# A change to a kernel

A Trainium2 kernel in raw Bass. Each change is traced through the code before it is run; then its result is given, and at the end why.

## The inputs

From the reference program:

~~~python
D_MODEL = 1024
BATCH = 1
SEQ = 256
DEPTH = 1
MEM_TOKENS = 256
EPS = 1e-6
MLA_HEADS = 8
MLA_NOPE = 64
MLA_ROPE = 32
MLA_V = 64
MLA_Q_RANK = 256
MLA_KV_RANK = 128
ROPE_BASE = 10000.0
Q_BLOCK = 128
HY_WIDTH = D_MODEL - MLA_HEADS * MLA_V
HY_ORDER = 2
HY_DIRS = 2
HY_BANDS = 16
HY_EMB = 1 + 2 * HY_BANDS
HY_FFN = 64
HY_TARGET = 1e-2
HY_FAST_PCT = 0.3
HY_SLOW_PCT = 1.5
OFF_Q = 0
OFF_KV = OFF_Q + MLA_Q_RANK
OFF_KR = OFF_KV + MLA_KV_RANK
OFF_HY = OFF_KR + MLA_ROPE
IN_COLS = OFF_HY + 3 * HY_WIDTH
MEM_HEADS = 4
MEM_HEAD_DIM = D_MODEL // MEM_HEADS
N_GROUPS = 4
EXPERTS_PER_GROUP = 8
TOP_K_IN_GROUP = 2
D_EXPERT = 256
D_MIX = D_MODEL
D_LRU = D_MIX // 2
D_ATTN = D_MIX - D_LRU
N_LRU_BLOCKS = 8
LRU_BLOCK = D_LRU // N_LRU_BLOCKS
CONV_WIDTH = 4
LRU_C = 8.0
N_HEADS = 8
HEAD_DIM = D_ATTN // N_HEADS
MOBA_BLOCK = 256
MOBA_TOPK = 3
Q_CHUNK = 32
REL_BUCKETS = 32
REL_MAX_DIST = 128
N_EXPERTS = N_GROUPS * EXPERTS_PER_GROUP
EXPERT_TOPK = 2
MOE_ROWS = 128
N_MOD = 6
def setup_inputs(seed=0):
    out = dict(first_inputs(seed))
    for name, value in second_inputs(seed + 1).items():
        if name != "x":
            out[name + "_2"] = value
    return out
def setup_inputs(seed=0):
    import zlib
    import numpy as np
    out = dict(_drawn_inputs(seed))
    spreads = {}
    factors = {'q_norm_g': 2.975,
     'hy_freq': 5.737,
     'attn_out_g': 3.166,
     'hy_out_g': 2.954,
     'cross_norm_g': 8.0,
     'mem_norm_g': 5.685,
     'ffn_norm_g': 3.702,
     'b_route_group': 7.656,
     'b_route_expert': 4.25,
     'final_norm_g': 20.798,
     'b_ada_2': 3.617,
     'conv_b_2': 8.0,
     'w_gate_a_2': 3.259,
     'b_gate_a_2': 64.0,
     'b_gate_x_2': 23.312,
     'rel_bias_2': 2.814,
     'norm_lru_g_2': 94.589,
     'norm_attn_g_2': 79.118,
     'ln1_b_2': 2.69,
     'b_router_group_2': 38.42,
     'b_router_expert_2': 60.756,
     'ln2_b_2': 2.76}
    for name, (base, spread) in spreads.items():
        noise = np.random.default_rng([zlib.crc32(name.encode()), seed]).standard_normal(out[name].shape)
        drawn = base * np.exp(spread * noise) if base else spread * noise
        out[name] = __import__('jax').numpy.asarray(drawn.astype(out[name].dtype))
    for name, factor in factors.items():
        out[name] = (out[name] * factor).astype(out[name].dtype)
    return out
~~~

## The kernel

This version passes the check below. Parts that the changes do not touch are left out, as marked.

~~~python
import itertools
from contextlib import ExitStack
import concourse.bass as bass
import numpy as np
from concourse import mybir
F32 = mybir.dt.float32
F32R = mybir.dt.float32r
I32 = mybir.dt.int32
ALU = mybir.AluOpType
ACT = mybir.ActivationFunctionType
AXX = mybir.AxisListType.X
P = 128
S = 256
D = 1024
KD = D // P
TT = S // P
H1, NOPE, ROPE, VD = 8, 64, 32, 64
# ... lines 18 to 22 left out
XH, XHD = 4, 256
G, EPG = 4, 8
NE = G * EPG
FE = 256
NPAIR = 2 * S
WIN = {1: 32, 2: 64}
PAD = 64
SORTED = NPAIR + PAD
NX = {b: NPAIR // w for b, w in WIN.items()}
XSTART, XEXPERT, XRANK, XCOUNT = {1: NE, 2: NE - 1}, {1: NE + 16, 2: 2 * NE - 1}, {1: NE + 40, 2: 2 * NE + 7}, {1: NE + 32, 2: 2 * NE + 15}
XORDER, TURNED = NE, 8
RING = 4
# ... lines 35 to 38 left out
BUCKETS, MAX_DIST = 32, 128
# ... lines 40 to 63 left out
def _tables():
# ... lines 65 to 74 left out
    put("iota", np.tile(np.arange(NPAIR), (P, 1)))
# ... lines 76 to 90 left out
    scale = (NOPE + ROPE) ** -0.5
# ... lines 92 to 123 left out
    onehot = np.zeros((P, 2 * S), f)
    onehot[bucket, np.arange(2 * S)] = 1
    return t, dft, filt, feat, onehot
UNITS = [("filt", 2048 + 2048 + 512 + 64 + 256 + 64 + 64), ("lat", KD * LAT), ("hy0", KD * HW), ("hy1", KD * HW), ("hy2", KD * HW),
# ... lines 128 to 137 left out
FEAT = S + 2 * FFN
# ... lines 139 to 154 left out
EXPERT = {1: (6, 7, 5, 0), 2: (4, 5, 6, 7)}
# ... lines 156 to 164 stand in the diff
           ("ga", 2, (5, 6)), ("gx", 2, (7, 0)), ("ak", 2, (1, 2)), ("g1r", 2, (3, 4))]
# ... lines 166 to 189 left out
ADA_SETS = {_i: _s for _s in ((0, 7), (7, 9), (9, 10), (10, 12)) for _i in range(*_s)}
# ... lines 191 to 204 left out
NORMS = [(_t, 2) for _t in ("xn_x", "xn_m", "ao_n", "z_n", "xn_c", "xn_r1", "xn_u", "xn_r2")]
def upto(order, tag, t=None):
    n = 0
    for name, w in order:
        if name == tag:
            return n + (w if t is None else t + 1)
        n += w
    raise KeyError(tag)
def two_blocks(nc, A, out):
    ctx = ExitStack()
    with ctx:
# ... lines 216 to 218 left out
        def sem(name):
            if name not in made:
                made[name] = ctx.enter_context(nc.semaphore(name))
            return made[name]
        tab = sb("tab", [P, NTAB])
        col = sb("col", [P, NCOL])
        X = sb("X", [P, TT, D])
        ROW = sb("ROW", [P, TT * D])
# ... lines 227 to 244 left out
        bias_rows = nc.dram_tensor("bias_rows", (H1, 2 * S), F32, kind="Internal").ap()
        def three(ap, a):
            return ap.rearrange("p (a b) -> p a b", a=a)
        HT = three(HTf[:, :], KD)
        XN = three(XNf[:, :], TT)
        def T(name, rows=P):
            return tab[0:rows, TAB_AT[name]:TAB_AT[name] + dict(TABS)[name]]
        def C(name, k=0, w=1, rows=P):
            return col[0:rows, COL_AT[name] + k:COL_AT[name] + k + w]
        ident, ones, stack = T("ident"), T("ones"), T("stack")
# ... lines 255 to 259 left out
        def area(at, n):
            assert at + n <= AR
            return arena[:, at:at + n]
# ... lines 263 to 295 left out
        xsT, behind = three(area(0, KD * SORTED), KD), three(area(KD * SORTED + NPAIR + 2048, 2048), 4)
        at = 2 * KD * SORTED
        gu_sb = area(at, 512)
        expert_at = at
        def expert_tiles(b):
            w = WIN[b]
            return (w, area(expert_at + 512, 4 * w), area(expert_at + 768, 2 * w), three(area(expert_at + 3328, 2 * w), 2),
                    area(expert_at + 2048, 2 * KD * w).rearrange("p (i k w) -> p i k w", i=2, k=KD))
# ... lines 304 to 307 left out
        sel = three(area(at + 3584, 1024), TT)
        y_high, y_low, y_gated = area(at + 1024, 512), area(at + 1536, 512), area(KD * SORTED + NPAIR, 512)
        onto = {1: three(area(at + 2560, 512), 2), 2: three(area(KD * SORTED, 512), 2)}
        listed, listed_x = [area(at + 3072 + 64 * q, 64).rearrange("p (e c) -> p e c", c=2) for q in range(2)]
# ... lines 312 to 325 stand in the diff
            assert route_at + used["route"] <= AR
# ... lines 327 to 339 left out
        def take(pe, stage, j=0):
            b, use = place(stage, j)
            assert use == taken[b], (stage, j, taken)
            taken[b] += 1
            if use:
                pe.wait_ge(sem(f"bank_free{b}"), use)
            return bank[b]
        def full(last, stage, j=0):
            last.then_inc(sem(f"bank_full{place(stage, j)[0]}"), 1)
        def got(eng, stage, j=0):
            b, use = place(stage, j)
            eng.wait_ge(sem(f"bank_full{b}"), use + 1)
            return bank[b]
        def free(last, stage, j=0):
            last.then_inc(sem(f"bank_free{place(stage, j)[0]}"), 1)
        def ready(eng, stage, j=0):
            b, use = place(stage, j)
            eng.wait_ge(sem(f"bank_free{b}"), use + 1)
        def expert_banks(b):
            return [bank[i] for i in EXPERT[b]]
# ... lines 360 to 383 left out
        def R(ap):
            return bass.AP(rounded[ap.tensor.name], ap.offset, ap.ap)
# ... lines 386 to 432 left out
        gmx, gex, gsum, pgrp = route(2), three(route(8), TT), route(2), route(2)
# ... lines 434 to 436 left out
        m1, m2, i1, i2, ex2 = [route(2) for _ in range(5)]
        w_both = route(4)
        w1, w2 = w_both[:, 0:2], w_both[:, 2:4]
# ... lines 440 to 445 left out
        counts, starts, nx, xincl, xex = [route(32) for _ in range(5)]
# ... lines 447 to 458 stand in the diff
        block = ctx.enter_context(nc.Block())
        W_MOE = [A["experts"], A["experts_2"]]
        @block.sync
        def _(sp):
# ... lines 463 to 465 left out
            def experts(b):
                base = MOE_AT[b]
                w = W_MOE[b]
                if b == 0:
                    sp.wait_ge(sem("skip_z"), TT * ORDER)
                    for j in range(2):
# ... lines 472 to 483 stand in the diff
                                 ).then_inc(sem(f"outside{n % 2}"), 16)
# ... lines 485 to 490 stand in the diff
                    filled("cnt2")
                    beside_ring(2, 1)
# ... lines 493 to 507 stand in the diff
                    return w[bass.ds(e, 1)].rearrange("a p f -> p (a f)")
                for e in range(RING + ways, first):
# ... lines 510 to 542 left out
            at = dict(UNITS)["filt"] - FEAT
# ... lines 544 to 572 left out
        def _(pe):
            mm, tr = nc.tensor.matmul, nc.tensor.transpose
            def occupy(stage, j, n, w=ident, x=T("iota")[:, 0:256]):
                b, use = place(stage, j)
                if use:
                    pe.wait_ge(sem(f"bank_free{b}"), use)
                for _ in range(n):
                    mm(bank[b][:, 0:256], w, x, start=True, stop=True)
# ... lines 581 to 583 left out
                    pe.wait_ge(sem("normed"), upto(NORMS, ready_sem, t))
# ... lines 585 to 818 left out
                        pe.wait_ge(sem("normed"), upto(NORMS, "ao_n" if j < 2 else "z_n", t))
# ... lines 820 to 870 left out
            def moe(b):
# ... lines 872 to 884 left out
                full(last, f"rt{b}")
# ... lines 886 to 892 stand in the diff
                if b == 2:
                    pe.wait_ge(sem("diag2"), 2)
                def start_sum(js):
                    for j in js:
                        acc[j] = take(pe, f"sct{b}", j)
# ... lines 898 to 904 stand in the diff
                    mm(out, T("tri"), M12, start=True, stop=False)
# ... lines 906 to 916 left out
# ... lines 917 to 954 stand in the diff
                    if b == 2:
                        for k in range(KD):
                            for g in range(2):
                                last = mm(gu_bank[g * wide:(g + 1) * wide, 0:256], xw[:, k, :],
                                          w[k // 4][:, k % 4, g * 256:(g + 1) * 256], start=k == 0, stop=k == KD - 1)
# ... lines 960 to 966 stand in the diff
                    for c in range(4 if b == 1 else 2):
                        last = tr(guT_bank[:, c * P:(c + 1) * P], gu_sb[:, c * P:(c + 1) * P], ident)
                    return last
# ... lines 970 to 1002 left out
                ways = 3 - b
# ... lines 1004 to 1007 left out
                def beside_ring(e):
                    return e - RING + 2 * (b - 1) if isinstance(e, int) and RING <= e < RING + ways else None
                def gate_arrived(e, r):
                    n = beside_ring(e)
                    if n is not None:
                        pe.wait_ge(sem(f"outside{n % 2}"), 48 * b)
                        return outside[n][0]
                    q = rung(e, r)
                    i = base + r - ways * in_turn(e)
                    pe.wait_ge(sem(f"slot_full{slot(base + q)}"), (e - r) * (16 // RING) + 16 * (i // RING + 1))
                    return halves(ring[:, slot(base + q), :])
# ... lines 1019 to 1027 left out
                def step(e, r, first=()):
                    if 1 not in first:
# ... lines 1030 to 1032 left out
                        gu_T().then_inc(sem(f"guT_done{b}"), 1)
# ... lines 1034 to 1051 stand in the diff
                        gu_T().then_inc(sem(f"guT_done{b}"), 1)
# ... lines 1053 to 1056 left out
                        down(down_arrived(e - 1, (r - 1) % RING)).then_inc(sem(f"down_done{b}"), 1)
# ... lines 1058 to 1063 stand in the diff
                    for r in range(RING):
# ... lines 1065 to 1069 left out
                pe.wait_ge(sem(f"hb{b}"), last_step + 1)
                down(down_arrived(last_step, last_step % RING), hb_x[b], list_bank).then_inc(sem(f"down_done{b}"), 1)
                pe.wait_ge(sem(f"y_low{b}"), last_step)
                to_tokens(0).then_inc(sem(f"to_tokens{b}"), 1)
                with pe.If(n > 0):
# ... lines 1075 to 1089 stand in the diff
                        to_tokens(0).then_inc(sem(f"to_tokens{b}"), 1)
# ... lines 1091 to 1213 left out
        def _(act):
            A_ = nc.scalar.activation
            steps = [0]
            def link(ins):
                steps[0] += 1
                ins.then_inc(sem("act_step"), 1)
                act.wait_ge(sem("act_step"), steps[0])
# ... lines 1221 to 1454 left out
                half_squares("mo", 0, t, ssq_r)
# ... lines 1456 to 1486 stand in the diff
                def gate_silu():
# ... lines 1488 to 1490 left out
                def silu(e):
                    act.wait_ge(sem("gsum1" if b == 1 else "guT_done2"), e + 1)
                    gate_silu().then_inc(sem(f"silu{b}"), 1)
                def evac_gu(e, first=False):
                    act.wait_ge(sem(f"gu_done{b}"), e + 1)
# ... lines 1496 to 1509 left out
                for e in range(RING):
# ... lines 1511 to 1532 stand in the diff
                act.wait_ge(sem("routed"), 2 * b - 1)
# ... lines 1534 to 1536 left out
                if b == 1:
                    act.wait_ge(sem("cur1"), NE)
                    act.wait_ge(sem("down_done1"), NE)
                    A_(R(y_last), list_bank[:, :], ACT.Copy, scale=cur[:, 1, 1:2]).then_inc(sem("y_high1"), 1)
                if b == 2:
                    act.wait_ge(sem("y_gated2"), NE)
# ... lines 1543 to 1551 stand in the diff
                        else:
# ... lines 1553 to 1570 left out
            act.wait_ge(sem("bias_out"), 16)
# ... lines 1572 to 1612 left out
            A_(th[:, :, :], th[:, :, :], ACT.Sqrt).then_inc(sem("mult"), 1)
# ... lines 1614 to 1702 left out
        def _(dve):
# ... lines 1704 to 1706 left out
            def link(ins):
                steps[0] += 1
                ins.then_inc(sem("dve_step"), 1)
                dve.wait_ge(sem("dve_step"), steps[0])
# ... lines 1711 to 1717 left out
                    V.tensor_scalar(dst(t), src(t), rstd[:, t:t + 1], None, ALU.mult).then_inc(sem("normed"), 1)
# ... lines 1719 to 1997 left out
                    V.tensor_scalar(XN[:, t, :], X[:, t, :], rstd[:, t:t + 1], None, ALU.mult).then_inc(sem("normed"), 1)
# ... lines 1999 to 2051 left out
            def window(e, i, table=0, top=NPAIR):
                return dve.value_load(tabi[0:1, bass.ds(table + e, 1)] if not isinstance(e, int)
                                      else tabi[0:1, table + e:table + e + 1], min_val=0, max_val=top)
            def moe(b):
                if b == 1:
                    scaled("r", dev_r, rstd_r, "xn_r1")
                    gain, shift = (lambda k: C("ffn_norm_g", k)), None
# ... lines 2059 to 2071 stand in the diff
                lg = three(ps[:, 0:128], TT)[:, :, 0:G + NE]
# ... lines 2073 to 2103 left out
                free(of_tokens(got(dve, f"cnt{b}")), f"cnt{b}")
# ... lines 2105 to 2136 stand in the diff
                    if k == KD - 1:
                        sorted_part(k, ps, slice(0, WIN[b])).then_inc(sem("pad"), 1)
                    free(sorted_part(k, ps, slice(WIN[b] if k == KD - 1 else 0, NPAIR)), f"gx{b}", k)
                if b == 2:
                    sorted_out(1)
                rank_of_slot(b, iota[:, 0:WIN[b]]).then_inc(sem("lists"), 1)
                if b == 1:
                    ready(dve, "adac8")
                    ready(dve, "adac9")
# ... lines 2146 to 2166 stand in the diff
                def to_slots(e, i, first=False, lists=listed, column=None):
# ... lines 2168 to 2189 left out
                gu_bank, guT_bank, d_bank, list_bank = expert_banks(b)
                def gate_sum():
                    return V.reduce_sum(three(gu_sum, 4),
                                        guT_bank[:, :].rearrange("p (c g w) -> p c w g", c=4, g=P // wide), AXX)
# ... lines 2194 to 2199 left out
                        dve.wait_ge(sem("guT_done1"), e + 1)
                        gate_sum().then_inc(sem("gsum1"), 1)
# ... lines 2202 to 2206 left out
                c1, s1, x1, xi1, xe1 = counts[r, :], starts[r, :], nx[r, :], xincl[r, :], xex[r, :]
# ... lines 2208 to 2212 left out
                shift, moved = XNf[0:1, 1600:1600 + NE - TURNED], XNf[0:1, 1632:1632 + NE - 1 - TURNED]
# ... lines 2214 to 2221 left out
                    V.tensor_copy(tabi[0:1, XORDER + TURNED - 1:XORDER + TURNED], T("iota")[r, TURNED - 1:TURNED])
# ... lines 2223 to 2256 left out
                    link(V.tensor_tensor(mk, mk, each(T("iota")[r, 0:NE]), ALU.mult))
# ... lines 2258 to 2295 left out
                last_step = NE - 1
                xi = 0
# ... lines 2298 to 2316 left out
                else:
# ... lines 2318 to 2327 left out
                    dve.wait_ge(sem("bias_out"), 16)
                    dve.wait_ge(sem("y_high1"), NE)
                    V.scalar_tensor_tensor(out=R(y_last_low), in0=list_bank[:, :], scalar=cur[:, 1, 1:2], in1=R(y_last),
                                           op0=ALU.mult, op1=ALU.subtract).then_inc(sem("y_low1"), 1)
                dve.wait_ge(sem(f"gu_done{b}"), last_step + 1)
                with dve.If(extras > 0):
                    with dve.Fori(0, extras) as j:
# ... lines 2335 to 2349 stand in the diff
                                      ).then_inc(sem(f"cur{b}"), 1)
                        dve.wait_ge(sem(f"cur{b}"), j * 3 + (last_step + 4))
                        dve.wait_ge(sem(f"to_tokens{b}"), j + last_step)
# ... lines 2353 to 2355 left out
                        if b == 2:
                            dve.wait_ge(sem("extra_down2"), j + 2)
                            gated(xi).then_inc(sem("extra_d2"), 1)
# ... lines 2359 to 2361 left out
            def gained(j, total=None):
# ... lines 2363 to 2365 left out
                cols = slice((j % 2) * 512, (j % 2 + 1) * 512)
# ... lines 2367 to 2382 left out
                V.tensor_scalar(XN[:, t, :], X[:, t, :], mean, rstd_n[0][:, t:t + 1], sub, ALU.mult).then_inc(sem("normed"), 1)
# ... lines 2384 to 2448 left out
            dve.wait_ge(sem("mult"), 1)
# ... lines 2450 to 2588 left out
                                ).then_inc(sem("normed"), 1)
# ... lines 2590 to 2592 left out
            def last_norm(t, mean, sub):
# ... lines 2594 to 2599 left out
                for u in range(2):
                    cols = slice(u * 512, (u + 1) * 512)
# ... lines 2602 to 2614 left out
        def _(pool):
            G_ = nc.gpsimd
            steps = [0]
            def link(ins):
                steps[0] += 1
                ins.then_inc(sem("pool_step"), 1)
                pool.wait_ge(sem("pool_step"), steps[0])
# ... lines 2622 to 2655 left out
                    pool.wait_ge(sem("skip_z"), TT * n + t + 1)
# ... lines 2657 to 2663 stand in the diff
            pool.wait_ge(sem("mask_row"), 1)
# ... lines 2665 to 2667 left out
            pool.dma_start(ROW[:, 0:1024], A["gates_w"]).then_inc(sem("gates_w"), 16)
# ... lines 2669 to 2692 left out
def _arrays(i):
    t, dft, filt, feat, onehot = _tables()
# ... lines 2695 to 2698 left out
    cols = []
# ... lines 2700 to 2751 left out
~~~

## The check

Each version is built for the chip and then run in the instruction-level simulator with its race detector on. The run must end, and the outputs must be finite and agree with the reference within bounds. A version can fail by a data race, a semaphore race, a deadlock, NaN or inf, wrong values, a read of memory that it has not written, or a refusal by the build. The simulator fills memory that was never written with NaN and refuses most reads of bytes that still belong to an earlier tile. The race detector takes semaphore waits and drains, with what follows from them, as order. Queue order serves between TensorE's matmuls and transposes, except in the row-tile case below; on another engine it does not order a compute instruction's write after an earlier compute instruction's read, whatever the distance. It also counts as data races, when nothing orders them, two engines on one PSUM bank and 32-partition quadrant, reads included; two matmuls from different row tiles of one tiling mode into one bank and quadrant; and two Pool instructions in which different Q7 cores both read or both write the same 16 partitions, the cores being counted from each operand's start partition. A wait on an engine's compute instruction covers its earlier compute instructions. Most reads of SBUF or PSUM bytes last written under another tensor's name are refused, padding included.

## Change 1, to the kernel above

~~~diff
--- before.py
+++ after.py
@@ -156,9 +156,8 @@
 def _moe_stages(b):
     one = b == 1
     return [(f"rT{b}", 4, ((5, 6, 1, 0), (7, 4, 5, 6))[b - 1])] + [(f"rt{b}", 1, ((2,), (4,))[b - 1]), (f"rl{b}", 1, ((3,), (5,))[b - 1])] \
-        + ([("cnt1", 1, (7,)), ("cns1", 1, (0,)), ("sct1", 4, (1, 2, 3, 4))] if one else [("sct2", 4, (0, 1, 2, 3)), ("cnt2", 1, (6,)), ("cns2", 1, (7,))]) \
-        + [(f"gx{b}", 8, ((5, 6, 7, 0, 5, 6, 7, 0), (4, 5, 6, 7, 4, 5, 6, 7))[b - 1])] \
-        + ([("slots1", 1, (0,)), ("bias", 1, (5,))] if one else [("slots2", 1, (5,))])
+        + ([("bias", 1, (5,)), ("cnt1", 1, (0,)), ("cns1", 1, (7,)), ("sct1", 4, (1, 2, 3, 4)), ("slots1", 1, (7,))] if one else
+           [("sct2", 4, (0, 1, 2, 3)), ("cnt2", 1, (6,)), ("cns2", 1, (7,)), ("gx2", 8, (4, 5, 6, 7, 4, 5, 6, 7)), ("slots2", 1, (5,))])
 STAGES += _moe_stages(1)
 STAGES += [("ada10", 1, (1,))]
 STAGES += [("uT", 4, (3, 4, 5, 6)), ("xl", 2, (7, 0)), ("adac11", 1, (2,)), ("aq", 2, (3, 4)),
@@ -312,14 +311,16 @@
         hb_x = {b: three(area(at + 3456, 2 * w), 2) for b, w in WIN.items()}
         y_last, y_last_low = area(at + 5632, 512), area(at + 6144, 512)
         turn_x, cur = area(at + 3200, 64), three(area(at + 3296, 4), 2)
-        ranked = {b: area(at + 4608, 512).rearrange("p (q g s) -> p q g s", q=4, s=w) for b, w in WIN.items()}
-        pairs = area(at + 5120, 256).rearrange("p (q e c) -> p q e c", q=4, c=2)
-        alpha = area(at + 5376, P)
+        ranked = {b: area(o, 512).rearrange("p (q g s) -> p q g s", q=4, s=WIN[b]) for b, o in ((1, at + 4672), (2, at + 4608))}
+        sorted_at, picked = three(area(at + 3584, TT * (NPAIR + WIN[1])), TT), area(8704, 128).rearrange("p (i t w) -> p i t w", i=2, t=TT)
+        rows_sb = area(8192, 512)
+        pairs = area(at + 5184, 256).rearrange("p (q e c) -> p q e c", q=4, c=2)
+        alpha = area(at + 5440, P)
         xn_high = three(area(KD * SORTED + NPAIR, 2048), TT)
         xn_low = three(area(KD * SORTED + NPAIR + 2048, 2048), TT)
         diag2 = three(HTf[:, 0:1024], KD)
         oneh, relb, brow = area(at + 5632, 512), area(at + 5504, H1), area(at + 6144, 512)
-        turned = area(0, S)
+        turned = {1: area(8832, S), 2: area(0, S)}
         route_at = at + 6656
         def route(n):
             used["route"] += n
@@ -447,12 +448,11 @@
         g2half = route(512)
         pos_both = route(4)
         pos1, pos2 = pos_both[:, 0:2], pos_both[:, 2:4]
-        mk8, tm8, mk8b = [{1: three(x1, NX[1]), 2: three(XNf[:, 512 * q:512 * q + NX[2] * NE], NX[2])}
-                          for q, x1 in enumerate((area(KD * SORTED, 512), area(at + 3584, 512), area(at + 4096, 512)))]
+        mk8, tm8, mk8b = [{1: three(area(4096 + 512 * q, 512), NX[1]),
+                           2: three(XNf[:, 512 * q:512 * q + NX[2] * NE], NX[2])} for q in range(3)]
         xst, xid, xrk = [{1: area(at + 5632 + q, 16), 2: XNf[:, 1536 + q:1552 + q]} for q in (0, 16, 32)]
-        by_tile = three(area(KD * SORTED + NPAIR, 4096), 4)
-        outside = (((three(XNf[:, :], 4), three(HTf[:, :], 4)), ROW[:, :]),
-                   ((by_tile[:, :, 0:512], by_tile[:, :, 512:1024]), X[:, :, :].rearrange("p t d -> p (t d)")),
+        outside = (((three(area(4096, 2048), 4), three(area(6144, 2048), 4)), ROW[:, :]),
+                   ((three(area(0, 2048), 4), three(area(2048, 2048), 4)), HTf[:, :]),
                    ((three(HTf[:, :], 4), X[:, :, :].rearrange("p t (q c) -> p (t q) c", q=2)),
                     xn_low.rearrange("p t d -> p (t d)")))
         prod4, rank4 = route(128).rearrange("p (k t e) -> p k t e", k=2, t=TT), route(4)
@@ -472,12 +472,12 @@
                         k, use = place("mixT", j)
                         sp.wait_ge(sem(f"bank_full{k}"), use + 1)
                     sp.dma_start(outside[0][1], w[RING, :, GU:SLOT]).then_inc(sem("outside0"), 16)
-                for e in range(RING):
+                first = 3 * RING
+                ways = 2 - b
+                def in_ring(e):
                     load(base + e, w[e, :, 0:GU], GU)
                     sp.dma_start(ring[:, slot(base + e), GU:SLOT], w[e, :, GU:SLOT]
                                  ).then_inc(sem(f"slot_down{e}"), 16)
-                first = 3 * RING
-                ways = 2 - b
                 def beside_ring(n, q):
                     e = RING + n % 2
                     sp.dma_start(outside[n][0][q], three(w[e, :, q * GU // 2:(q + 1) * GU // 2], 4)
@@ -485,6 +485,12 @@
                 def filled(stage, j=0):
                     k, use = place(stage, j)
                     sp.wait_ge(sem(f"bank_full{k}"), use + 1)
+                for e in range(RING):
+                    if b == 0 and e == 2:
+                        filled(f"xv{XH - 1}")
+                        for q in range(2):
+                            beside_ring(0, q)
+                    in_ring(e)
                 if b == 1:
                     filled("rt2")
                     beside_ring(2, 0)
@@ -493,15 +499,10 @@
                     filled("gx2", KD - 1)
                     sp.dma_start(outside[2][1], w[RING, :, GU:SLOT]).then_inc(sem("outside0"), 16)
                 else:
-                    sp.wait_ge(sem("xn_low"), TT)
+                    for q in range(2):
+                        beside_ring(1, q)
                     filled("rt1")
-                    for q in range(2):
-                        beside_ring(0, q)
-                    filled("cns1")
                     sp.dma_start(outside[1][1], w[RING + 1, :, GU:SLOT]).then_inc(sem("outside1"), 16)
-                    for q in range(2):
-                        filled("gx1", 4 * q + 3)
-                        beside_ring(1, q)
                 def in_order(at_):
                     e = sp.value_load(tabi[0:1, bass.ds(at_, 1)] if not isinstance(at_, int) else tabi[0:1, at_:at_ + 1],
                                       min_val=0, max_val=NE - 1)
@@ -886,7 +887,7 @@
                 ps = take(pe, f"rl{b}")
                 ready(pe, f"rt{b}")
                 for t in range(TT):
-                    last = mm(ps[:, t * 64:t * 64 + G + NE], turned[:, t * P:(t + 1) * P], stack[:, 0:G + NE],
+                    last = mm(ps[:, t * 64:t * 64 + G + NE], turned[b][:, t * P:(t + 1) * P], stack[:, 0:G + NE],
                               start=True, stop=True)
                 full(last, f"rl{b}")
                 acc = {}
@@ -898,7 +899,12 @@
                         mm(acc[j][:, :], ident if b == 1 else alpha, X[:, j // 2, (j % 2) * 512:(j % 2 + 1) * 512],
                            start=True, stop=False)
                 start_sum(range(3 if b == 1 else 4))
-                occupy(f"cnt{b}", 0, 2)
+                if b == 1:
+                    pe.wait_ge(sem("onehot"), 32)
+                    pe.wait_ge(sem("mask_row"), 1)
+                    ps = take(pe, "bias")
+                    full(mm(ps[0:H1, :], relb[0:BUCKETS + 1, :], oneh[0:BUCKETS + 1, :], start=True, stop=True), "bias")
+                occupy(f"cnt{b}", 0, b)
                 pe.wait_ge(sem("hot"), 2 * b - 1)
                 ps = take(pe, f"cnt{b}")
                 def token_places(out, more):
@@ -917,38 +923,54 @@
                 for t in range(TT):
                     last = mm(ps[:, 2 * NE:4 * NE], ones, hits[:, t, 0:2 * NE], start=t == 0, stop=t == TT - 1)
                 full(last, f"cns{b}")
-                occupy(f"gx{b}", 0, 1 if b == 1 else 2)
+                if b == 2:
+                    occupy("gx2", 0, 2)
                 def gather(k, t):
                     for i, x in enumerate((xn_high, xn_low)):
                         last = mm(gx[k][:, :], R(x[:, t, k * P:(k + 1) * P]), R(sel[:, t, :]),
                                   start=t + i == 0, stop=t + i == TT)
                     if t:
                         full(last, f"gx{b}", k)
-                gx = [take(pe, f"gx{b}", k) for k in range(3)]
-                for t in range(TT):
-                    pe.wait_ge(sem(f"sel{b}"), t + 1)
-                    pe.wait_ge(sem("xn_low"), TT * (b - 1) + t + 1)
-                    for k in range(3):
-                        gather(k, t)
-                for k in range(3, KD):
-                    gx.append(take(pe, f"gx{b}", k))
+                def gather_all():
                     for t in range(TT):
-                        gather(k, t)
-                for k in range(KD - 1):
-                    ready(pe, f"gx{b}", k)
-                pe.wait_ge(sem("pad"), 3 * b)
+                        pe.wait_ge(sem("sel2"), t + 1)
+                        pe.wait_ge(sem("xn_low"), t + 1)
+                        for k in range(3):
+                            gather(k, t)
+                    for k in range(3, KD):
+                        gx.append(take(pe, "gx2", k))
+                        for t in range(TT):
+                            gather(k, t)
+                    for k in range(KD - 1):
+                        ready(pe, "gx2", k)
+                    pe.wait_ge(sem("pad"), 5)
+                if b == 2:
+                    gx = [take(pe, "gx2", k) for k in range(3)]
+                    gather_all()
                 def beside_first():
                     pe.wait_ge(sem("lists"), b)
                     ps = take(pe, f"slots{b}")
                     full(slot_lists(b, ps), f"slots{b}")
-                    if b == 1:
-                        pe.wait_ge(sem("onehot"), 32)
-                        pe.wait_ge(sem("mask_row"), 1)
-                        ps = take(pe, "bias")
-                        full(mm(ps[0:H1, :], relb[0:BUCKETS + 1, :], oneh[0:BUCKETS + 1, :], start=True, stop=True), "bias")
                 gu_bank, guT_bank, d_bank, list_bank = expert_banks(b)
                 wide, gu_sum, sg, hb, xwin = expert_tiles(b)
                 sides = P // wide
+                def token_rows(i):
+                    for h in range(2):
+                        for t in range(TT):
+                            g = wide * (2 * h + t)
+                            last = mm(list_bank[g:g + wide, :], picked[:, i, t, :], XN[:, t, h * 512:(h + 1) * 512], start=True, stop=True)
+                    return last
+                def rows_T():
+                    for c in range(4):
+                        last = tr(list_bank[:, c * P:(c + 1) * P], rows_sb[:, c * P:(c + 1) * P], ident)
+                    return last
+                def gather_rows(e, i):
+                    pe.wait_ge(sem("picked"), e + 1)
+                    pe.wait_ge(sem("xwin1"), e)
+                    token_rows(i).then_inc(sem("gathered"), 1)
+                def gather_T(e):
+                    pe.wait_ge(sem("rows_sb"), e + 1)
+                    rows_T().then_inc(sem("rows_T"), 1)
                 def halves(w):
                     return three(w[:, 0:GU // 2], 4), three(w[:, GU // 2:GU], 4)
                 def gate_up(xw, w):
@@ -960,7 +982,7 @@
                         return last
                     for k in range(KD):
                         g = wide * (k % sides)
-                        last = mm(gu_bank[g:g + wide, :], xw[:, k, :], w[k // 4][:, k % 4, :],
+                        last = mm(gu_bank[g:g + wide, :], xw[:, 2 * (k % 4) + k // 4, :], w[k // 4][:, k % 4, :],
                                   start=k < sides, stop=k >= KD - sides)
                     return last
                 def gu_T():
@@ -1034,18 +1056,24 @@
                         if b == 2 and isinstance(e, int) and e == last_step:
                             pe.wait_ge(sem("extra_x2"), 1)
                             slot_lists(b, list_bank).then_inc(sem("list2"), 1)
+                        if b == 1 and not (isinstance(e, int) and e == last_step):
+                            gather_T(e + 1)
+                    first_window = isinstance(e, int) and e == 0
+                    if b == 1:
+                        pe.wait_ge(sem("xwin1"), e + 1)
+                    elif not first_window:
+                        pe.wait_ge(sem("xwin2"), e)
+                    gate_up(xsT[:, :, 0:wide] if first_window and b == 2 else xwin[:, r % 2], gate_arrived(e, r)).then_inc(sem(f"gu_done{b}"), 1)
+                    if first_window:
                         if b == 1:
-                            for _ in range(1 if isinstance(e, int) and e < unrolled else 3):
-                                mm(list_bank[:, 0:256], ident, T("iota")[:, 0:256], start=True, stop=True)
-                    first_window = isinstance(e, int) and e == 0
-                    if not first_window:
-                        pe.wait_ge(sem(f"xwin{b}"), e)
-                    gate_up(xsT[:, :, 0:wide] if first_window else xwin[:, r % 2], gate_arrived(e, r)).then_inc(sem(f"gu_done{b}"), 1)
-                    if first_window:
+                            gather_rows(1, 1)
+                            gather_T(1)
                         beside_first()
                     if 0 not in first:
                         pe.wait_ge(sem(f"y_low{b}"), e - 1)
                         to_tokens(r % 2).then_inc(sem(f"to_tokens{b}"), 1)
+                    if b == 1 and not (isinstance(e, int) and e + 2 > last_step):
+                        gather_rows(e + 2, r % 2)
                     if isinstance(e, int) and e == last_step:
                         pe.wait_ge(sem(f"hb{b}"), e)
                         pe.wait_ge(sem(f"gu_sb{b}"), e + 1)
@@ -1058,6 +1086,12 @@
                 unrolled = 2 * RING
                 last_step = NE - 1
                 looped = NE - RING
+                if b == 1:
+                    ready(pe, "cnt1")
+                    pe.wait_ge(sem("picked"), 1)
+                    token_rows(0).then_inc(sem("gathered"), 1)
+                    gather_T(0)
+                    ready(pe, "rT1", 1)
                 for e in range(unrolled):
                     step(e, e % RING, ({0: (0, 1), 1: (0,)}).get(e, ()))
                 with pe.Fori(unrolled, looped - RING + 1, RING) as e0:
@@ -1075,15 +1109,19 @@
                     with pe.Fori(0, n) as j:
                         w = ring[:, slot(base + 4 - 2 * b), :]
                         pe.wait_ge(sem(f"extra_x{b}"), j + b)
+                        if b == 1:
+                            pe.wait_ge(sem("y_low1"), NE)
+                            token_rows(0).then_inc(sem("gathered"), 1)
+                            gather_T(j + NE)
+                            pe.wait_ge(sem("xwin1"), j + NE + 1)
                         pe.wait_ge(sem(f"extra_w{b}"), j * 16 + 16)
                         gate_up(xwin[:, 0], halves(w)).then_inc(sem(f"extra_gu{b}"), 1)
                         if b == 1:
-                            pe.wait_ge(sem("y_low1"), NE)
                             slot_lists(b, list_bank)
                         pe.wait_ge(sem(f"extra_gs{b}"), j + 1)
                         if b == 2:
                             slot_lists(b, gu_bank)
-                        gu_T().then_inc(sem(f"extra_gT{b}"), 1)
+                        gu_T().then_inc(sem(f"guT_done{b}"), 1)
                         pe.wait_ge(sem(f"extra_h{b}"), j + 1)
                         down(w[:, GU:SLOT], hb_x[b]).then_inc(sem(f"extra_down{b}"), 1)
                         pe.wait_ge(sem(f"extra_d{b}"), j * (b + 1) + (b + 1))
@@ -1456,31 +1494,37 @@
             high(act, "mo1", (3,))
             link(A_(idle, eps_2, ACT.Sqrt))
             deviations("mo", ssq_r, eps_r, dev_r, 2)
+            def rows_out(e):
+                act.wait_ge(sem("gathered"), e + 1)
+                A_(rows_sb, expert_banks(1)[3][:, :], ACT.Copy).then_inc(sem("rows_sb"), 1)
             def moe(b):
                 if b == 1:
                     gain, shift = (lambda k: C("ffn_norm_g", k)), None
                 else:
                     gain, shift = (lambda k: mod[:, 32 + k:33 + k]), (lambda k: mod[:, 24 + k:25 + k])
-                act.wait_ge(sem("normed"), upto(NORMS, f"xn_r{b}", 0))
-                A_(R(xn_high[:, 0, :]), XN[:, 0, :], ACT.Copy).then_inc(sem("xn_high"), 1)
                 if b == 2:
+                    act.wait_ge(sem("normed"), upto(NORMS, "xn_r2", 0))
+                    A_(R(xn_high[:, 0, :]), XN[:, 0, :], ACT.Copy).then_inc(sem("xn_high"), 1)
                     A_(alpha, ident, ACT.Copy, scale=ALPHA).then_inc(sem("diag2"), 1)
                 channel_evac(f"rT{b}", HT, 4, gain, shift)
-                A_(R(xn_high[:, 1, :]), XN[:, 1, :], ACT.Copy).then_inc(sem("xn_high"), 1)
+                if b == 2:
+                    A_(R(xn_high[:, 1, :]), XN[:, 1, :], ACT.Copy).then_inc(sem("xn_high"), 1)
                 ps = got(act, f"rt{b}")
-                free(A_(turned, ps[:, 0:S], ACT.Copy), f"rt{b}")
+                free(A_(turned[b], ps[:, 0:S], ACT.Copy), f"rt{b}")
                 link(A_(idle, eps_2, ACT.Exp))
                 act.wait_ge(sem("logits"), 2 * b - 1)
                 A_(ex2, m2, ACT.Exp).then_inc(sem("logit_exp"), 1)
                 act.wait_ge(sem("logits"), 2 * b)
                 A_(gex, cand4, ACT.Exp).then_inc(sem("logit_exp"), 1)
-                for k in (0, 1, 2, 3, 4, 6) if b == 1 else range(0, KD, 2):
-                    ps = got(act, f"gx{b}", k)
-                    if shift is None:
-                        last = A_(xsT[:, k, 0:NPAIR], ps[:, :], ACT.Copy, scale=gain(k))
-                    else:
-                        last = A_(xsT[:, k, 0:NPAIR], ps[:, :], ACT.Identity, scale=gain(k), bias=shift(k))
-                    free(last, f"gx{b}", k)
+                if b == 1:
+                    rows_out(0)
+                    ps = got(act, "bias")
+                    free(A_(brow[0:H1, :], ps[0:H1, :], ACT.Copy), "bias")
+                    ready(act, "bias")
+                    act.dma_start(bias_rows, brow[0:H1, :]).then_inc(sem("bias_out"), 16)
+                for k in range(0, KD * (b - 1), 2):
+                    ps = got(act, "gx2", k)
+                    free(A_(xsT[:, k, 0:NPAIR], ps[:, :], ACT.Identity, scale=gain(k), bias=shift(k)), "gx2", k)
                 gu_bank, guT_bank, d_bank, list_bank = expert_banks(b)
                 wide, gu_sum, sg, hb, xwin = expert_tiles(b)
                 gu_cols = 512 if b == 1 else 256
@@ -1511,22 +1555,25 @@
                     if e >= 1:
                         silu(e - 1)
                     evac_gu(e, e == 0)
+                    if b == 1:
+                        if e == 0:
+                            rows_out(1)
+                        rows_out(e + 2)
                     if e >= 1:
                         weigh(e - 1, (e - 1) % 2)
-                    elif b == 1:
-                        ps = got(act, "bias")
-                        free(A_(brow[0:H1, :], ps[0:H1, :], ACT.Copy), "bias")
-                        ready(act, "bias")
-                        act.dma_start(bias_rows, brow[0:H1, :]).then_inc(sem("bias_out"), 16)
                 looped = NE - RING
                 with act.Fori(RING, looped - RING + 1, RING) as e0:
                     for r in range(RING):
                         silu(e0 + (r - 1))
                         evac_gu(e0 + r)
+                        if b == 1:
+                            rows_out(e0 + (r + 2))
                         weigh(e0 + (r - 1), (r - 1) % 2)
                 for e in range(looped, NE - 1):
                     silu(e - 1)
                     evac_gu(e)
+                    if b == 1 and e + 2 < NE:
+                        rows_out(e + 2)
                     weigh(e - 1, (e - 1) % 2)
                 silu(NE - 2)
                 evac_gu(NE - 1)
@@ -1543,9 +1590,11 @@
                     A_(R(y_last), y_gated, ACT.Copy).then_inc(sem("y_high2"), 1)
                 with act.If(n > 0):
                     with act.Fori(0, n) as j:
+                        if b == 1:
+                            rows_out(j + NE)
                         act.wait_ge(sem(f"extra_gu{b}"), j + 1)
                         A_(gu_sb[:, 0:gu_cols], gu_bank[:, 0:gu_cols], ACT.Copy).then_inc(sem(f"extra_gs{b}"), 1)
-                        act.wait_ge(sem("extra_sum1" if b == 1 else "extra_gT2"), j + 1)
+                        act.wait_ge(sem("gsum1" if b == 1 else "guT_done2"), j + NE + 1)
                         gate_silu().then_inc(sem(f"extra_s{b}"), 1)
                         if b == 1:
                             act.wait_ge(sem("extra_down1"), j + 2)
@@ -2059,13 +2108,28 @@
                 else:
                     gain, shift = (lambda k: mod[:, 32 + k:33 + k]), (lambda k: mod[:, 24 + k:25 + k])
                 V.memset(ahead_of[:, :, 0:1], 0.0)
+                def scaled_tokens(i):
+                    x = expert_tiles(1)[4][:, i]
+                    link(V.reduce_sum(x, expert_banks(1)[3][:, :].rearrange("p (k t w) -> p k w t", k=KD, t=TT), AXX))
+                    by_half = x.rearrange("p (c h) w -> p c h w", h=2)
+                    gains = C("ffn_norm_g", 0, KD).rearrange("p (h c) -> p c h", h=2)
+                    return V.tensor_tensor(by_half, by_half, gains.unsqueeze(3).broadcast_to([P, 4, 2, WIN[1]]), ALU.mult)
+                def tokens_in(e, i):
+                    dve.wait_ge(sem("rows_T"), e + 1)
+                    if not (isinstance(e, int) and e < 2):
+                        dve.wait_ge(sem("gu_done1"), e - 1)
+                    scaled_tokens(i).then_inc(sem("xwin1"), 1)
+                def pick(e, i):
+                    s = window(e, i)
+                    V.tensor_copy(picked[:, i], sorted_at[:, :, bass.ds(s, WIN[1])]).then_inc(sem("picked"), 1)
                 channel_evac(f"rT{b}", HT, 4, gain, shift)
                 def split_low(t):
-                    dve.wait_ge(sem("xn_high"), TT * (b - 1) + t + 1)
+                    dve.wait_ge(sem("xn_high"), t + 1)
                     V.tensor_tensor(R(xn_low[:, t, :]), XN[:, t, :], R(xn_high[:, t, :]), ALU.subtract
                                     ).then_inc(sem("xn_low"), 1)
-                split_low(0)
-                split_low(1)
+                if b == 2:
+                    split_low(0)
+                    split_low(1)
                 ps = got(dve, f"rl{b}")
                 dve.wait_ge(sem("bias_r"), 32)
                 dve.wait_ge(sem("zeros"), 3)
@@ -2105,32 +2169,53 @@
                 ready(dve, f"cnt{b}")
                 link(V.reduce_sum(pos_both, prod4.rearrange("p k t e -> p (k t) e"), AXX))
                 iota = T("iota")
-                for t in range(TT):
-                    link(V.tensor_scalar(R(sel[:, t, :]), iota, pos1[:, t:t + 1], None, ALU.is_equal))
-                    V.scalar_tensor_tensor(out=R(sel[:, t, :]), in0=iota, scalar=pos2[:, t:t + 1], in1=R(sel[:, t, :]),
-                                           op0=ALU.is_equal, op1=ALU.add).then_inc(sem(f"sel{b}"), 1)
-                dve.wait_ge(sem("logit_exp"), 2 * b - 1)
-                dve.wait_ge(sem("logit_exp"), 2 * b)
-                link(V.reduce_sum(gsum, gex, AXX))
-                link(V.reciprocal(pgrp, gsum))
-                link(V.tensor_scalar(w2, ex2, 1.0, None, ALU.add))
-                link(V.reciprocal(w1, w2))
-                link(V.tensor_tensor(w1, w1, pgrp, ALU.mult))
-                link(V.tensor_tensor(w2, w1, ex2, ALU.mult))
+                def places(to, n, t):
+                    return V.tensor_scalar(to, iota[:, 0:n], pos1[:, t:t + 1], None, ALU.is_equal)
+                def second_places(to, n, t):
+                    return V.scalar_tensor_tensor(out=to, in0=iota[:, 0:n], scalar=pos2[:, t:t + 1], in1=to, op0=ALU.is_equal, op1=ALU.add)
+                if b == 2:
+                    for t in range(TT):
+                        link(places(R(sel[:, t, :]), NPAIR, t))
+                        second_places(R(sel[:, t, :]), NPAIR, t).then_inc(sem("sel2"), 1)
+                else:
+                    places(picked[:, 0, 0, :], WIN[1], 0)
+                    link(places(picked[:, 0, 1, :], WIN[1], 1))
+                    second_places(picked[:, 0, 0, :], WIN[1], 0)
+                    second_places(picked[:, 0, 1, :], WIN[1], 1).then_inc(sem("picked"), 1)
+                    places(sorted_at[:, 0, 0:NPAIR], NPAIR, 0)
+                    link(places(sorted_at[:, 1, 0:NPAIR], NPAIR, 1))
+                    second_places(sorted_at[:, 0, 0:NPAIR], NPAIR, 0)
+                    second_places(sorted_at[:, 1, 0:NPAIR], NPAIR, 1)
+                    tokens_in(0, 0)
+                    V.memset(sorted_at[:, :, NPAIR:NPAIR + WIN[1]], 0.0).then_inc(sem("pad"), 1)
+                def weights():
+                    dve.wait_ge(sem("logit_exp"), 2 * b - 1)
+                    dve.wait_ge(sem("logit_exp"), 2 * b)
+                    link(V.reduce_sum(gsum, gex, AXX))
+                    link(V.reciprocal(pgrp, gsum))
+                    link(V.tensor_scalar(w2, ex2, 1.0, None, ALU.add))
+                    link(V.reciprocal(w1, w2))
+                    link(V.tensor_tensor(w1, w1, pgrp, ALU.mult))
+                    link(V.tensor_tensor(w2, w1, ex2, ALU.mult))
+                if b == 2:
+                    weights()
                 ps = got(dve, f"cns{b}")
                 V.tensor_copy(tabi[0:1, 0:NE], ps[0:1, 3 * NE:4 * NE]).then_inc(sem("pad"), 1)
                 V.tensor_copy(counts[0:1, :], ps[0:1, 2 * NE:3 * NE])
                 V.tensor_copy(starts[0:1, :], ps[0:1, 3 * NE:4 * NE])
+                if b == 1:
+                    dve.wait_ge(sem("pad"), 2)
+                    pick(1, 1)
                 free(of_tokens(ps), f"cns{b}")
                 ready(dve, f"cns{b}")
                 link(V.reduce_sum(rank4, prod4.rearrange("p k t e -> p (k t) e"), AXX))
+                if b == 1:
+                    weights()
                 V.tensor_tensor(pairs[:, :, :, 0].rearrange("p (k t) e -> p k t e", k=2), M_both,
                                 T("negt").unsqueeze(1).unsqueeze(3).broadcast_to([P, 2, TT, NE]), ALU.mult)
                 V.tensor_tensor(pairs[:, :, :, 1], M_both.rearrange("p k t e -> p (k t) e"),
                                 w_both.unsqueeze(2).broadcast_to([P, 4, NE]), ALU.mult)
                 def sorted_part(k, ps, cols):
-                    if shift is None:
-                        return V.tensor_scalar(xsT[:, k, cols], ps[:, cols], gain(k), None, ALU.mult)
                     return V.tensor_scalar(xsT[:, k, cols], ps[:, cols], gain(k), shift(k), ALU.mult, ALU.add)
                 def sorted_out(k):
                     ps = got(dve, f"gx{b}", k)
@@ -2146,21 +2231,31 @@
                     link(V.tensor_scalar(mod[:, 8:16], mod[:, 8:16], 1.0, None, ALU.add))
                     V.tensor_scalar(mod[:, 32:40], mod[:, 32:40], 1.0, None, ALU.add).then_inc(sem("mod"), 1)
                 wide, gu_sum, sg, hb, xwin = expert_tiles(b)
-                V.memset(xsT[:, :, NPAIR:SORTED], 0.0).then_inc(sem("pad"), 1)
-                dve.wait_ge(sem("pad"), 3 * b - 2)
-                second = window(1, 1)
-                for k in range(5 if b == 1 else 3, KD, 2):
-                    sorted_out(k)
-                dve.wait_ge(sem("pad"), 3 * b)
-                for k in range(0, KD):
-                    ready(dve, f"gx{b}", k)
-                V.tensor_copy(xwin[:, 1], xsT[:, :, bass.ds(second, wide)]).then_inc(sem(f"xwin{b}"), 1)
+                if b == 1:
+                    tokens_in(1, 1)
+                    pick(2, 0)
+                    pick(3, 1)
+                if b == 2:
+                    V.memset(xsT[:, :, NPAIR:SORTED], 0.0).then_inc(sem("pad"), 1)
+                    dve.wait_ge(sem("pad"), 3)
+                    second = window(1, 1)
+                    for k in range(3, KD, 2):
+                        sorted_out(k)
+                    dve.wait_ge(sem("pad"), 5)
+                    for k in range(0, KD):
+                        ready(dve, "gx2", k)
+                    V.tensor_copy(xwin[:, 1], xsT[:, :, bass.ds(second, wide)]).then_inc(sem("xwin2"), 1)
                 free(slots_out(listed, got(dve, f"slots{b}")), f"slots{b}")
                 ready(dve, f"slots{b}")
                 if b == 2:
                     for j in range(2):
                         ready(dve, "g2r", j)
                 def x_window(e, i):
+                    if b == 1:
+                        tokens_in(e, i)
+                        if not (isinstance(e, int) and e + 2 >= NE):
+                            pick(e + 2, i)
+                        return
                     s = window(e, i)
                     dve.wait_ge(sem(f"gu_done{b}"), e - 1)
                     V.tensor_copy(xwin[:, i], xsT[:, :, bass.ds(s, wide)]).then_inc(sem(f"xwin{b}"), 1)
@@ -2335,15 +2430,17 @@
                         s = dve.value_load(tabi[0:1, bass.ds(XSTART[b] + (b - 1) + j, 1)], min_val=0, max_val=NPAIR)
                         rank = dve.value_load(tabi[0:1, bass.ds(XRANK[b] + (b - 1) + j, 1)], min_val=0, max_val=S - wide)
                         ex = dve.value_load(tabi[0:1, bass.ds(XEXPERT[b] + (b - 1) + j, 1)], min_val=0, max_val=NE - 1)
-                        V.tensor_copy(xwin[:, xi], xsT[:, :, bass.ds(s, wide)])
+                        V.tensor_copy(xwin[:, xi] if b == 2 else picked[:, 0], (xsT if b == 2 else sorted_at)[:, :, bass.ds(s, wide)])
                         V.tensor_copy(turn_x[:, 0:wide], iota[:, bass.ds(rank, wide)]).then_inc(sem(f"cur{b}"), 1)
                         dve.wait_ge(sem(f"cur{b}"), j * 3 + (last_step + 2))
                         rank_of_slot(b, turn_x[:, 0:wide]).then_inc(sem(f"extra_x{b}"), 1)
                         if b == 1:
-                            dve.wait_ge(sem("extra_gT1"), j + 1)
-                            gate_sum().then_inc(sem("extra_sum1"), 1)
+                            dve.wait_ge(sem("rows_T"), j + NE + 1)
+                            scaled_tokens(0).then_inc(sem("xwin1"), 1)
+                            dve.wait_ge(sem("guT_done1"), j + NE + 1)
+                            gate_sum().then_inc(sem("gsum1"), 1)
                         else:
-                            dve.wait_ge(sem("extra_gT2"), j + 1)
+                            dve.wait_ge(sem("guT_done2"), j + NE + 1)
                         slots_out(listed_x, list_bank if b == 1 else gu_bank).then_inc(sem(f"cur{b}"), 1)
                         dve.wait_ge(sem(f"cur{b}"), j * 3 + (last_step + 3))
                         V.tensor_copy(cur[:, xi, :], listed_x[:, bass.ds(ex, 1), :].rearrange("p e c -> p (e c)")
@@ -2657,7 +2754,7 @@
             root(["m"], ssq_m, rstd_m, D, EPS1, "m")
             root(["ao"], ssq_o[:, 0:2], rstd_o[:, 0:2], HW, EPS1, "ao")
             root(["z"], ssq_o[:, 2:4], rstd_o[:, 2:4], HW, EPS1, "z")
-            got(pool, "rt1")
+            got(pool, f"xv{XH - 1}")
             pool.dma_start(oneh, A["onehot"]).then_inc(sem("onehot"), 16)
             pool.dma_start(relb[0:BUCKETS, :], A["rel_bias_2"]).then_inc(sem("onehot"), 16)
             G_.memset(relb[BUCKETS:BUCKETS + 1, :], NEG).then_inc(sem("mask_row"), 1)
~~~

### Trace

1. The hunks, in order.
- Stages of block 1: `bias` bank 5 first, `cnt1` bank 0, `cns1` and `slots1` bank 7, `gx1` removed.
- New areas: `sorted_at`, `picked` 8704–8832, `rows_sb` 8192–8704, `turned[1]` 8832–9088; `ranked[1]`, `pairs`, `alpha` move by 64.
- `mk8/tm8/mk8b[1]` move to 4096–5632; `outside[0]` gate/up to 4096–8192; `outside[1]` to 0–4096 and `HTf`.
- SP: `beside_ring(0, q)` after `xv3`; `beside_ring(1, q)` without waits; the `HTf` load after `rt1`.
- PE: `bias` matmul earlier; `token_rows`, `rows_T`, `gather_rows`, `gather_T` into `list_bank` (bank 0); permuted `xw` index; semaphores `picked`, `gathered`, `rows_sb`, `rows_T`, `xwin1`; `extra_gT` replaced by `guT_done`.
- ACT: `rows_out`; `xn_high` for block 2 only; bias evacuation earlier.
- DVE: `scaled_tokens`, `tokens_in`, `pick`; `pad` and `xn_low` counts renumbered.
- Pool: waits on `xv3` instead of `rt1`.

2. Layout. `KD*SORTED` = 4608, `at` = 9216. `sorted_at` spans at+3584 to at+3584+1088 = at+4672, where `ranked[1]` begins; it ends at at+5184, `pairs` at at+5440, `alpha` at at+5568. `alpha` now covers `relb` (at+5504 to 5512). `alpha` is written only under `b == 2`, after ACT has waited on the bias bank in block 1, so the matmul reading `relb` is complete. The areas between 8192 and 9088 are disjoint and below 9216. `route_at` is unchanged.

3. Layout of the gathered values. `token_rows` writes partition group g = 32(2h+t) with `picked[:, i, t].T @ XN[:, t, h*512:...]`: four column tiles, K = 128, M = 32, one row tile, legal in one bank. `rows_T` gives column c·128 + 64h + 32t + w. The view `(k t w)` with k = 8 reads k = 2c+h, and the sum over t gives `x[p, 2c+h, w]` for channel (4h+c)·128+p. The gains view `(h c) -> c h` selects column 4h+c. `gate_up` reads `2*(k%4) + k//4`: for k = 5, h = 1, c = 1, index 3 = 2c+h. The values match.

4. `picked`, `xwin1` counts. The direct write gives `picked` = 1, `pick(1)` 2, `pick(2)` 3, `pick(3)` 4, then `x_window(e)` adds `pick(e+2)` up to `pick(31)` = 32. `gather_rows(e)` waits e+1. Does `pick(2, 0)` overwrite slot 0 before `token_rows(0)` read it? `tokens_in(0)` waited `rows_T` ≥ 1, a later PE instruction. `pick(3, 1)` follows `tokens_in(1)`, which waits `rows_T` ≥ 2, after `token_rows(1)`. In general `pick(e+2)` follows the `rows_T` ≥ e+1 wait. Both slots are safe.

5. Bank 0 round trip. Trip 0: `ready(pe, "cnt1")` frees bank 0, `token_rows(0)`, ACT `rows_out(0)` waits `gathered` ≥ 1, `gather_T(0)` waits `rows_sb` ≥ 1, DVE waits `rows_T` ≥ 1. `gather_rows(e)` waits `xwin1` ≥ e, so the reduce of e−1 has left the bank. `rows_out(e+1)` overwrites `rows_sb` after `gathered` ≥ e+2, incremented by a matmul after `rows_T(e)`. Step 29 issues `gather_rows(31)`, step 30 `gather_T(31)`, step 31 neither, and its `xwin1` ≥ 32 wait precedes the final `down` into `list_bank`. Each access has its wait.

6. Deadlock at the start? PE step 0: `xwin1` ≥ 1, `gate_up`, then `picked` ≥ 2 needs `pick(1)`, which needs `cns1` (issued earlier on PE) and `tokens_in(0)`. `gather_T(1)` needs `rows_out(1)`, behind `evac_gu(0, True)` on ACT; that function's lines after its `gu_done1` ≥ 1 wait are left out. `beside_first` waits `lists`, posted by DVE before `tokens_in(1)`. ACT then blocks in `rows_out(2)` on `gathered` ≥ 3, which needs `xwin1` ≥ 2 and `picked` ≥ 3, both ahead of DVE's `got slots1`. ACT's bias wait before this depends on Pool's one-hot loads after `xv3`. No cycle appears in the printed lines.

7. `pad`. Block 1: the memset gives 1, the `tabi` copy 2; DVE waits ≥ 2, then `window` and `pick(1)`. That wait is on DVE's own later instruction and so covers the `second_places` writes into `sorted_at`. Block 2: `tabi` copy 3, `sorted_out(1)` (k ≠ 7) none, memset 4, k = 7 gives 5; the waits are 3 and 5. All increments come from one engine in order. `sorted_out` is no longer called with b = 1. The wait of 3 is met by one fixed increment.

8. Same-engine hazards on DVE. `link(places(picked[:,0,1]))` covers both `places` before the read-modify-write; the same holds for `sorted_at`. `xwin[:, i]` is rewritten after `gu_done1` ≥ e−1. `prod4` is rewritten by `of_tokens(ps)` after the linked reduce. A window start reaches 512 at most, plus 32 = 544, the row length. These close.

9. `mk8[1]`, `tm8[1]`, `mk8b[1]` overlap `outside[0]` gate half 0 (4096–6144), the weights of expert 4. Is the table built before `gate_up(4)` has read them? The first writers are in left-out lines 2223–2256, and their waits are not printed. The relocation is harmless only if those lines run after `gu_done1` ≥ 5; `x_window(6)` supplies that wait, but the position of the table code cannot be seen.

10. Early DMAs. `beside_ring(0)` writes 4096–8192 after `xv3` is full, and `beside_ring(1)` writes 0–4096 after the same wait. Pool writes `oneh`, `relb` after it too. The cross-attention tiles in the arena are left out, so whether later readers (the output projection `mo`) use those bytes cannot be decided. `turned[1]` was moved out of 0–256, which removes the one printed clash. The `HTf` load waits `rt1` full, whose matmuls follow the `rT1` evacuation into `HT`; no printed line reads `HT` afterwards in block 1. `outside0` totals 48 from three DMAs and `outside1` 48, matching `48 * b`.

11. Banks. `guT_bank` is 7, shared with `slots1`; `gu_T(0)` waits are partly left out. `d_bank` 5 held `bias`, now freed earlier by ACT. `gu_bank` 6 gets `ready(pe, "rT1", 1)`, replacing the order formerly given by `gx1`. Take order on bank 0 is `rT1`, `cnt1`; on bank 7 `cns1`, `slots1`; on bank 5 `rT1`, `bias`, consistent with the builder's assert.

12. Extras loop. `gathered`, `rows_sb`, `rows_T`, `xwin1` stand at 32; j = 0 waits for 33. `guT_done` and `gsum1` stand at 32 after 32 `gu_T` calls, so 33 is right. `extra_x1` follows the `cur1` wait that covers the `picked[:, 0]` copy. `y_low1` ≥ 32 frees bank 0 before `token_rows(0)`. `slot_lists` follows the `xwin1` wait. For j = 1, `extra_x1` ≥ 2 follows DVE's `slots_out` and its `cur1` wait; `picked[:, 0]` and `xwin[:, 0]` rewrites follow `rows_T` and `guT_done1` waits of trip 0. `rows_sb` is rewritten after `gathered`. `XN` is read in extras while `xst[1]` now... lives at at+5632, and `shift`, `moved` in `XNf` columns 1600–1655 would corrupt `XN` only if used for block 1; the `XORDER` table overlaps `XSTART[1]` = 32, which points to block 2 use, but the guard is left out.

13. Weighing. No printed line gives a certain fault. The remaining risks are the early DMAs of step 10, the overlap of step 9 and the bank 7 handover, all resting on unprinted lines. The riskiest printed access is `token_rows` into bank 0 against DVE's reduce, closed by `pe.wait_ge(sem("xwin1"), e)`. The forecast is a pass, with a data race the likeliest failure.

Verdict before the run: it passes the check (chance of passing: 62 in 100).

### Result

The version failed with a data race.

~~~text
RaceCondition: Single-core race (core 0)
READ(arena) without proper synchronization with prior op WRITE(arena) which is DVE instruction #520, but this READ is only synchronized with DVE instructions through #518.
Prior Instruction I-7049 : DVE TensorReduce wait:S[gu_done1]>=R[DVE_DVE_experts_fori_7033_i_snap_7036] out=[dt.float32@arena_set+11520:[[17408, 128], [1, 256]]] in=[dt.float32@bank0_set:[[512, 128], [64, 8], [1, 32], [32, 2]]] op=AluOpType.add axis=AxisListType.X  update:S[dve_step]++1
Current Instruction I-7051 : DVE TensorTensor wait:S[dve_step]>=118 out=[dt.float32@arena_set+11520:[[17408, 128], [1, 256]]] in=[dt.float32@arena_set+11520:[[17408, 128], [1, 256]], dt.float32@col_set+83:[[191, 128], [1, 4], [4, 2], [0, 32]]] op=AluOpType.mult  update:S[xwin1]++1
  Fil
~~~

## Trying a fix

The message (cut after "Fil") names both Vector instructions in `scaled_tokens`. The `reduce_sum`, DVE #520, writes `xwin`; the gain multiply reads it back, ordered only through #518 although it waits for `dve_step` at 118. `link` counts in Python while the code is written, so inside a `Fori` its wait is one constant, while each traversal raises `dve_step` again. The loop register in the `gu_done1` wait places the call in such a loop. Change 1 set it off by calling `link` from `x_window` and the extras loop; its surplus increments also loosen later `link` waits. The repair tried here is a count that grows with the window. The build has no semaphore left for it, so `xwin1` takes both instructions, two increments a window, and its three waits on PE are doubled.

~~~diff
--- before.py
+++ after.py
@@ -967,5 +967,5 @@
                 def gather_rows(e, i):
                     pe.wait_ge(sem("picked"), e + 1)
-                    pe.wait_ge(sem("xwin1"), e)
+                    pe.wait_ge(sem("xwin1"), e * 2)
                     token_rows(i).then_inc(sem("gathered"), 1)
                 def gather_T(e):
@@ -1061,5 +1061,5 @@
                     first_window = isinstance(e, int) and e == 0
                     if b == 1:
-                        pe.wait_ge(sem("xwin1"), e + 1)
+                        pe.wait_ge(sem("xwin1"), e * 2 + 2)
                     elif not first_window:
                         pe.wait_ge(sem("xwin2"), e)
@@ -1114,5 +1114,5 @@
                             token_rows(0).then_inc(sem("gathered"), 1)
                             gather_T(j + NE)
-                            pe.wait_ge(sem("xwin1"), j + NE + 1)
+                            pe.wait_ge(sem("xwin1"), j * 2 + (2 * NE + 2))
                         pe.wait_ge(sem(f"extra_w{b}"), j * 16 + 16)
                         gate_up(xwin[:, 0], halves(w)).then_inc(sem(f"extra_gu{b}"), 1)
@@ -2109,7 +2109,9 @@
                     gain, shift = (lambda k: mod[:, 32 + k:33 + k]), (lambda k: mod[:, 24 + k:25 + k])
                 V.memset(ahead_of[:, :, 0:1], 0.0)
-                def scaled_tokens(i):
+                def scaled_tokens(i, e):
                     x = expert_tiles(1)[4][:, i]
-                    link(V.reduce_sum(x, expert_banks(1)[3][:, :].rearrange("p (k t w) -> p k w t", k=KD, t=TT), AXX))
+                    V.reduce_sum(x, expert_banks(1)[3][:, :].rearrange("p (k t w) -> p k w t", k=KD, t=TT), AXX
+                                 ).then_inc(sem("xwin1"), 1)
+                    dve.wait_ge(sem("xwin1"), e * 2 + 1)
                     by_half = x.rearrange("p (c h) w -> p c h w", h=2)
                     gains = C("ffn_norm_g", 0, KD).rearrange("p (h c) -> p c h", h=2)
@@ -2119,5 +2121,5 @@
                     if not (isinstance(e, int) and e < 2):
                         dve.wait_ge(sem("gu_done1"), e - 1)
-                    scaled_tokens(i).then_inc(sem("xwin1"), 1)
+                    scaled_tokens(i, e).then_inc(sem("xwin1"), 1)
                 def pick(e, i):
                     s = window(e, i)
@@ -2437,5 +2439,5 @@
                         if b == 1:
                             dve.wait_ge(sem("rows_T"), j + NE + 1)
-                            scaled_tokens(0).then_inc(sem("xwin1"), 1)
+                            scaled_tokens(0, j + NE).then_inc(sem("xwin1"), 1)
                             dve.wait_ge(sem("guT_done1"), j + NE + 1)
                             gate_sum().then_inc(sem("gsum1"), 1)
~~~

Before window e `xwin1` stands at 2e, its reduce makes 2e + 1 and its multiply 2e + 2, so each wait names one definite instruction. The next reduce follows `rows_T`, whose matmuls come after the PE wait for 2e + 2, so no increment races. The extras continue from 64. A wait on `xwin1` in a left-out line would be met too early, and the `mk8` bytes or early loads may hide another fault; a pass remains likelier. Chance of passing: 70 in 100.

The patched version passed the check.

The pass bears out that a count which follows the window orders the multiply behind its own reduce in the loop of the message. Whether `extras` was above zero in the run is not printed, and the loop that calls `x_window` is left out, so that it fills each window once is not printed either. The patched version was not run on a chip. The patch cures the fault and gives up no printed overlap. "The build has no semaphore left for it" rests on no printed line.

## Why change 1 failed

The rule comes from the code of `link`: a count fixed at build time, on a semaphore that is only raised, orders at most one pass. Before the change a single `tensor_copy` filled `xwin`, and no second Vector instruction there read it back.

The Trainium skill, "VectorE: DVE Perf Modes", states that the drain does not make a same-engine read-after-write safe and reports stale reads on trn2, so a chip may be exposed too; this shape was not run.

The trace in hindsight. Step 8, "Same-engine hazards on DVE", never visited the reduce-then-multiply pair in `scaled_tokens`. Its sentence that "`link(places(picked[:,0,1]))` covers both `places`" is true, since that call runs once; its conclusion "These close" does not hold for the engine. The pair was skipped, and the linked `prod4` reduce of block 2 comes after the surplus increments, which loosen its wait. The conclusion was reached without reading `dve.wait_ge(sem("dve_step"), steps[0])` or asking how often each call executes.

The main DVE loop is left out, but the printed code showed the fault. `scaled_tokens(0)` is called inside `with dve.Fori(0, extras) as j:`, and the `isinstance(e, int)` guards in `tokens_in` and `x_window` show that `e` can be a register. Step 12 followed j = 0 and j = 1 on the other semaphores and skipped `dve_step`. Step 13 therefore wrongly found no printed fault and named `token_rows` as the riskiest access.

The suspicions of steps 9, 10 and 11 stand untouched in the patched version, where the simulator reported none.

To carry over. When a change adds a call to a helper that waits on a build-time counter, such as `link`, follow every caller to see whether it lands in a `Fori` body. There a wait for a count, on a semaphore that is only raised, orders the later trips only if its value grows with the loop register; a drain is other order that the check accepts. Count the second trip by hand, and then the waits on the same counter behind the loop.
